# A change to a kernel

A Trainium2 kernel in raw Bass. Each change is traced through the code before it is run; then its result is given, and at the end why.

## The inputs

From the reference program:

~~~python
D_MODEL = 2048
BATCH = 1
SEQ = 128
DEPTH = 1
DEC_BATCH = 1
DEC_SEQ = 128
PAST_LEN = 128
GRID_W = 64
GLA_W = D_MODEL // 2
CONV_W = D_MODEL - GLA_W
GLA_HEADS = 4
DV_HEAD = GLA_W // GLA_HEADS
DK_HEAD = DV_HEAD // 2
GLA_DK = GLA_HEADS * DK_HEAD
GATE_RANK = 16
GATE_TAU = 16.0
CHUNK = 64
CONV_K = 31
N_EXPERTS = 16
N_GROUPS = 4
EXPERTS_PER_GROUP = N_EXPERTS // N_GROUPS
TOP_K = 2
MOE_FF = D_MODEL // 2
EXPERT_BLOCK = 128
DEEPNORM_ALPHA = (2 * DEPTH) ** 0.25
DEEPNORM_BETA = (8 * DEPTH) ** -0.25
EPS = 1e-5
V_START = 2 * GLA_DK
V_END = V_START + GLA_W
SPLIT_POINTS = (GLA_DK, 2 * GLA_DK, V_END, V_END + GLA_W, V_END + GLA_W + GATE_RANK, V_END + GLA_W + 2 * GATE_RANK)
IN_COLS = SPLIT_POINTS[-1] + 2 * CONV_W
kernel_name = 'hybrid_gla_conformer_moe_diffusion_step'
~~~

The reference program's inputs, by name, type and shape:

~~~text
x_prompt: float32 [1, 128, 2048]
x_sample: float32 [1, 128, 2048]
state_gla: float32 [1, 1, 2, 4, 128, 256]
c: float32 [1, 2048]
c_ctx: float32 [2048]
w_mod: float32 [1, 2048, 12288]
b_mod: float32 [1, 12288]
w_in: float32 [1, 2048, 5152]
w_gate_up: float32 [1, 2, 16, 512]
b_gate: float32 [1, 2, 512]
gla_norm_g: float32 [1, 1024]
w_dw: float32 [1, 31, 1024]
b_dw: float32 [1, 1024]
conv_ln_g: float32 [1, 1024]
conv_ln_b: float32 [1, 1024]
w_out: float32 [1, 2048, 2048]
ln1_g: float32 [1, 2048]
ln1_b: float32 [1, 2048]
ln2_g: float32 [1, 2048]
ln2_b: float32 [1, 2048]
w_router: float32 [2048, 16]
b_router: float32 [16]
w_e_gate: float32 [1, 16, 2048, 1024]
w_e_up: float32 [1, 16, 2048, 1024]
w_e_down: float32 [1, 16, 1024, 2048]
~~~

## The kernel

This version passes the check below. Parts that the changes do not touch are left out, as marked.

~~~python
from contextlib import ExitStack
import concourse.bass as bass
from concourse import mybir
ALU = mybir.AluOpType
ACT = mybir.ActivationFunctionType
F32 = mybir.dt.float32
I32 = mybir.dt.int32
U32 = mybir.dt.uint32
AX = mybir.AxisListType
P = 128
G = 2
D = 2048
KT = D // P
BANK = 512
NQ = D // BANK
# ... lines 16 to 23 stand in the diff
RANK = 16
NE, NGRP, PER = 16, 4, 4
FF = 1024
FT = FF // P
# ... lines 28 to 31 left out
SLOTS = 8
UNIT = 2048
# ... lines 34 to 39 left out
U_BANKS = (5, 6, 0, 5)
BACK_BANKS = ((6, 0), (1, 6))
H2T_BANKS = (0, 1, 2, 7)
STEP_UNITS = 24
# ... lines 44 to 56 stand in the diff
                y_prompt, y_sample, new_state):
    with ExitStack() as ctx:
        def sb(name, shape, dt=F32):
            return ctx.enter_context(nc.sbuf_tensor(name, shape, dt))
        def sem(name):
            return ctx.enter_context(nc.semaphore(name))
        ps = [ctx.enter_context(nc.psum_tensor(f"bank{i}", [P, BANK], F32)) for i in range(8)]
        ring = sb("ring", [P, SLOTS, UNIT])
        xres = sb("xres", [P, G, D])
# ... lines 66 to 72 stand in the diff
        gcol = sb("gcol", [P, 3, CC])
        tapT = sb("tapT", [P, CC, 32])
        wr = sb("wr", [P, KT, NE])
        br = sb("br", [P, NE])
        bcol = sb("bcol", [P, 2, NQ, NQ])
        modcol = sb("modcol", [P, 2, NQ, NQ, 2])
        decay = sb("decay", [P, 2, 2, HEADS])
# ... lines 80 to 86 stand in the diff
            for d in dims:
                n *= d
            v = t[:, at:at + n]
            if len(dims) == 2:
                return v.rearrange("p (a b) -> p a b", a=dims[0])
            if len(dims) == 3:
                return v.rearrange("p (a b c) -> p a b c", a=dims[0], b=dims[1])
            return v
# ... lines 95 to 104 left out
        taprow = part(arena, 4096, 1024)
        posb = part(arena, 6144, D)
        rows = arena[0:88, 8192:8192 + P]
        h2 = part(arena, 0, G, D)
# ... lines 109 to 119 stand in the diff
        qTt = part(work, 3072, 2, HEADS, P)
        smid = part(work, 4096, 2, HEADS, DV)
        sig = part(work, 4096, G, 1024)
# ... lines 123 to 125 left out
        modpart = part(work, 0, 2, BANK)
        grelu = part(work, 0, 2, BANK)
        segrow = part(work, 3072, BANK)
# ... lines 129 to 149 stand in the diff
        used = sem("weights_used")
        s_zero = sem("zeroed")
        s_const, s_rows, s_tap, s_wz, s_wgu, s_s0, s_wr, s_bmod, s_ln, s_lnb, s_ln2 = [
            sem(n) for n in ("const_in", "rows_in", "taps_in", "wz_in", "wgu_in", "s0_in", "router_in",
                             "bmod_in", "ln1_in", "ln1_bcast_in", "ln2_bcast_in")]
        s_x = [sem("x_prompt_in"), sem("x_sample_in")]
        silu_c = sem("cond_silu")
        rows_ps, tap_ps, cond_rdy, tap_rdy, xpos = [sem(n) for n in (
            "rows_ps", "tap_ps", "cond_ready", "tap_ready", "pos_added")]
        xT_ps, xT_ev, part_ev, col_ps, bcol_rdy, col_rdy, h_dve, h_act = [sem(n) for n in (
            "xT_ps", "xT_evacuated", "modpart_evacuated", "modcol_ps", "bcol_ready", "modcol_ready",
            "h1_prompt", "h1_sample")]
        seg_out, seg_add, seg_dve = [sem(n) for n in ("seg_out", "seg_added", "seg_evacuated")]
        z_ps, z_ev, gate_ps, gate_out, gate_rdy = [sem(n) for n in (
            "z_ps", "z_evacuated", "gate_ps", "gate_out", "gate_ready")]
        ev = [sem(f"pass{i}_evacuated") for i in range(PASSES_IN)]
        uT_ps, uT_ev, conv_c, back_ps, back_var, back_sd, back_ev = [sem(n) for n in (
            "uT_ps", "uT_evacuated", "conv_chain", "conv_back_ps", "conv_var", "conv_sd", "conv_normed")]
        a_ps, a_exp, a_rdy, at_ps, at_ev, kv_ps, kv_ev, kv2_ps, o_ps, o_sq, o_rdy = [sem(n) for n in (
            "decays_ps", "decays_exp", "qk_decayed", "attn_ps", "attn_masked", "kv_ps", "state_mid", "kv2_ps",
            "o_ps", "o_rms", "o_ready")]
        fin_rdy, state_out = sem("final_state_ready"), sem("state_out")
        yT_ps, yT_ev, cT_ps, cT_ev = [sem(n) for n in ("yT_ps", "yT_evacuated", "cT_ps", "cT_evacuated")]
        g1_in, mod2_in, row2 = [sem(n) for n in ("g1_broadcast", "ln1_mod_broadcast", "ln1_mod_rows")]
        m_ev, ln_v, ln_s, xn_rdy, h2_rdy, h2T_ps, h2T_v, h2T_s, lg_ps = [sem(n) for n in (
            "m_evacuated", "ln1_var", "ln1_sd", "x_normed", "h2_ready", "h2T_ps", "h2T_dve", "h2T_act", "logits_ps")]
# ... lines 176 to 189 stand in the diff
        def pass_bank(p, i):
            return (4 * p + i) % 7
        def pass_end(p):
# ... lines 193 to 219 stand in the diff
            n = 0
            def unit(dst, src):
                nonlocal n
                if n >= SLOTS:
                    sp.wait_ge(used, n - SLOTS + 1)
                sp.dma_start(dst, src).then_inc(slot[n % SLOTS], 16)
# ... lines 226 to 252 left out
            def expert(t, e):
                for i in range(STEP_UNITS):
                    sl = i % SLOTS
                    r = i // 2
                    if i < 16:
                        w = w_e_gate if i % 2 == 0 else w_e_up
                        src = w[0, e, r * 256:(r + 1) * 256, :].rearrange("(i p) n -> p i n", i=2)
                        dst = ring[:, sl, :].rearrange("p (i n) -> p i n", i=2)
                    else:
                        src = w_e_down[0, e, (i - 16) * P:(i - 15) * P, :]
                        dst = ring[:, sl, :]
                    sp.wait_ge(used, t * STEP_UNITS + (PRE_UNITS + i - SLOTS + 1))
                    sp.dma_start(dst, src).then_inc(slot[sl], 16)
# ... lines 266 to 269 left out
            with sp.Fori(0, MAX_EXTRA) as j:
                go = sp.value_load(steps[0:1, 3, bass.ds(j + NE, 1)], min_val=0, max_val=1)
# ... lines 272 to 275 left out
        def _(pool):
# ... lines 277 to 283 left out
            def add_segment(s):
                pool.wait_ge(seg_out, s - 1)
                nc.gpsimd.tensor_tensor(modrow[:, s - 2, :], modrow[:, s - 2, :], segrow, ALU.add).then_inc(seg_add, 1)
            gates(1)
            pool.wait_ge(s_bmod, 32)
            add_segment(2)
            gates(0)
# ... lines 291 to 301 stand in the diff
                nc.gpsimd.tensor_tensor(xres[:, g, :], xres[:, g, :], lng, ALU.mult).then_inc(pch, 1)
            for g in range(G):
                pool.wait_ge(pch, g + 1)
                nc.gpsimd.tensor_tensor(xres[:, g, :], xres[:, g, :], lnb, ALU.add).then_inc(x1_rdy, 1)
# ... lines 306 to 319 stand in the diff
            pool.wait_ge(t_gain, 1)
            nc.gpsimd.tensor_tensor(acc[:, 0, :], acc[:, 0, :], lnb, ALU.add).then_inc(t_out[0], 1)
        @block.scalar
        def _(act):
            n = 0
            def link(ins):
                nonlocal n
# ... lines 327 to 333 stand in the diff
            act.dma_start(rows[32:40, :], r128(gla_norm_g[0])).then_inc(s_rows, 16)
            act.dma_start(rows[40:48, :], r128(conv_ln_g[0])).then_inc(s_rows, 16)
            act.dma_start(rows[48:56, :], r128(conv_ln_b[0])).then_inc(s_rows, 16)
            act.dma_start(rows[56:88, :], r128(b_mod[0, 0:2 * D])).then_inc(s_rows, 16)
            act.dma_start(taprow[0:TAPS, :], w_dw[0]).then_inc(s_tap, 16)
            act.dma_start(taprow[TAPS:TAPS + 1, :], b_dw).then_inc(s_tap, 16)
            act.dma_start(xres[:, 0, :], x_prompt[0]).then_inc(s_x[0], 16)
            act.dma_start(xres[:, 1, :], x_sample[0]).then_inc(s_x[1], 16)
# ... lines 342 to 344 left out
            for g in range(G):
                act.dma_start(modrow[g:97 + g:32, :, :], mod_rows[:, 2:6, :]).then_inc(s_bmod, 16)
            for i, w in enumerate((ln1_g, ln1_b)):
                for g in range(G):
                    act.dma_start(lnrow[g:97 + g:32, i, :], w[0].rearrange("(q j) -> q j", q=NQ)).then_inc(s_ln, 16)
# ... lines 350 to 373 left out
            def gates(g, banks):
                if g == 0:
                    act.wait_ge(gate_rdy, 2)
                for d in range(2):
                    dst = gg[:, g, d, :]
# ... lines 379 to 432 left out
            def broadcast(dst, place, signal):
                for g in range(G):
                    for q in range(NQ):
                        r = 32 * q + g
                        act.dma_start(dst[:, g, q * BANK:(q + 1) * BANK],
                                      modrow[r:r + 1, place, :].unsqueeze(1).broadcast_to([1, P, BANK])).then_inc(signal, 16)
# ... lines 439 to 454 left out
            act.wait_ge(h2_rdy, 2)
            act.dma_start(lng, ln1_g[0].partition_broadcast(P)).then_inc(s_lnb, 16)
            act.dma_start(lnb, ln1_b[0].partition_broadcast(P)).then_inc(s_lnb, 16)
            act.wait_ge(lmax, 1)
# ... lines 459 to 504 stand in the diff
                                     bias=small[:, 63:64]).then_inc(t_sd, 1)
            act.wait_ge(t_out[0], 1)
            act.dma_start(y_prompt[0], acc[:, 0, :]).then_inc(out_s, 16)
            for i in range(2):
                cs = slice(i * D // 2, (i + 1) * D // 2)
                act.wait_ge(t_out[1], i + 1)
                act.dma_start(y_sample[0, :, cs], acc[:, 1, cs]).then_inc(out_s, 16)
            act.wait_ge(out_s, 48)
        @block.tensor
        def _(pe):
            n = 0
            mm = nc.tensor.matmul
            tr = nc.tensor.transpose
            def arrive():
                pe.wait_ge(slot[n % SLOTS], 16 * (n // SLOTS + 1))
            pe.wait_ge(s_const, 16)
            pe.wait_ge(s_rows, 96)
            pe.wait_ge(silu_c, 1)
            tr(ps[6][:, 0:88], rows[:, :], ident[0:88, 0:88]).then_inc(rows_ps, 1)
# ... lines 524 to 558 left out
            def wide_pass(bank, us=range(PASS_UNITS), before=None, after=None):
                nonlocal n
                for u in us:
                    arrive()
                    for i in range(2):
                        kt = 2 * u + i
                        for k in range(4):
                            if before and kt == 0:
                                before(k)
                            g, hf = divmod(k, 2)
# ... lines 569 to 578 left out
            for b in range(8):
# ... lines 580 to 584 left out
                for i in range(4):
                    kt = 4 * (b % 4) + i
# ... lines 587 to 746 left out
            for i in range(G * 8):
                g, kt = divmod(i, 8)
# ... lines 749 to 756 left out
            for g in range(G):
                pe.wait_ge(h2_rdy, g + 1)
                for b in range(4):
                    if g:
                        pe.wait_ge((h2T_v, h2T_s)[b % 2], b // 2 + 1)
                    for i in range(4):
                        kt = 4 * b + i
# ... lines 764 to 773 left out
                last.then_inc(lg_ps, 1)
# ... lines 775 to 779 left out
            mm(ps[5][:, NE:2 * NE], ones, s_g[0], start=False, stop=True)
            mm(ps[5][:, 32:48], ones, s_g[0], start=True, stop=False)
            last = mm(ps[5][:, 32:48], ones, s_g[1], start=False, stop=True)
# ... lines 783 to 883 stand in the diff
            v = nc.vector
            def link(ins):
                nonlocal n
                n += 1
                ins.then_inc(dch, 1)
                dve.wait_ge(dch, n)
# ... lines 890 to 917 left out
            for qb in range(NQ):
# ... lines 919 to 924 left out
                for j in range(NQ):
                    kt = NQ * qb + j
# ... lines 927 to 930 left out
            for i in range(4):
                g, hf = divmod(i, 2)
                dve.wait_ge(ev[0], i + 1)
                cs = slice(hf * BANK, (hf + 1) * BANK)
# ... lines 935 to 942 left out
            for c0 in range(0, CC, 2):
                for k in range(TAPS):
                    for cc in (c0, c0 + 1):
                        src = uT[:, cc, :, k:k + P]
# ... lines 947 to 1030 left out
            for p in range(2):
                dve.wait_ge(used, PRE_UNITS - SEG_UNITS + (p - 1) * PASS_UNITS)
                for g in range(G):
                    for hf in range(2):
                        q = 2 * p + hf
                        cs = slice(q * BANK, (q + 1) * BANK)
                        ins = v.tensor_tensor(g1b[:, g, cs], ps[4 * p + 2 * g + hf][:, :], g1b[:, g, cs], ALU.mult)
                        ins.then_inc(m_ev, 1)
                        dve.wait_ge(m_ev, 4 * p + 2 * g + hf + 1)
                        link(v.scalar_tensor_tensor(xres[:, g, cs], xres[:, g, cs], ALPHA, g1b[:, g, cs], ALU.mult, ALU.add))
                        v.bn_stats(stats[:, g, q, :], xres[:, g, cs]).then_inc(dch, 1)
# ... lines 1042 to 1045 left out
            for g in range(G):
# ... lines 1047 to 1052 left out
                v.scalar_tensor_tensor(h2[:, g, :], h2[:, g, :], small[:, 42 + g:43 + g], B2b[:, g, :],
                                       ALU.mult, ALU.add).then_inc(h2_rdy, 1)
                for b in range(2):
                    dve.wait_ge(h2T_ps, 4 * g + 2 * b + 1)
                    v.tensor_copy(hT[:, 8 * b:8 * b + 4, g * P:(g + 1) * P],
                                  ps[H2T_BANKS[2 * b]][:, :].rearrange("p (k t) -> p k t", k=4)).then_inc(h2T_v, 1)
# ... lines 1059 to 1065 stand in the diff
            f3 = lambda i: rt[:, i, 0:32].rearrange("p (a b) -> p a b", b=PER)
            f8 = lambda i: rt[:, 13, 8 * i:8 * i + 8]
            b4 = lambda a: a.unsqueeze(2).broadcast_to([P, a.shape[1], PER])
            bN = lambda a: a.unsqueeze(2).broadcast_to([P, G, NE])
            g16 = lambda i: rt[:, i, 0:32].rearrange("p (g e) -> p g e", g=G)
            dve.wait_ge(s_wr, 32)
            dve.wait_ge(lg_ps, 2)
# ... lines 1073 to 1102 left out
            link(v.tensor_scalar(f(7), f(7), -1.0, None, ALU.add))
            ex = lambda i: extra[:, i, :].rearrange("p (j e) -> p j e", j=MAX_EXTRA)
            exs = lambda i: extra[:, i, 0:MAX_EXTRA]
            jn = lambda a: a.unsqueeze(1).broadcast_to([P, MAX_EXTRA, NE])
# ... lines 1107 to 1116 stand in the diff
                    link(v.tensor_copy(rt[:, b, 0:sh], rt[:, a, 0:sh]))
                    link(v.tensor_tensor(rt[:, b, sh:width], rt[:, a, sh:width], rt[:, a, 0:width - sh], ALU.add))
# ... lines 1119 to 1224 stand in the diff
                    dve.wait_ge(t_sd, 1)
                    link(v.reciprocal(small[:, 42:43], small[:, 40:41]))
                    v.tensor_scalar(acc[:, 0, :], acc[:, 0, :], small[:, 36:37], small[:, 42:43],
                                    ALU.subtract, ALU.mult).then_inc(t_nrm, 1)
            dve.wait_ge(s_ln2, 32)
            dve.wait_ge(t_sd, 2)
            link(v.reciprocal(small[:, 43:44], small[:, 41:42]))
            for i in range(2):
                cs = slice(i * D // 2, (i + 1) * D // 2)
# ... lines 1234 to 1240 left out
def _constants():
# ... lines 1242 to 1246 left out
    t[:, C_INCF:C_INCF + P] = np.where(same & (s <= m), -1 / TAU, 0.0)
    t[:, C_RESTF:C_RESTF + P] = np.where(same & (s > m), -1 / TAU, 0.0)
    t[:, C_INCB:C_INCB + P] = np.where(same & (s >= m), -1 / TAU, 0.0)
# ... lines 1250 to 1265 stand in the diff
    pr = (tok // 64).astype(np.float32)[:, None] * omega
    pc = (tok % 64).astype(np.float32)[:, None] * omega
    pos = np.concatenate([np.sin(pr), np.cos(pr), np.sin(pc), np.cos(pc)], axis=-1).astype(np.float32)
    return t, pos
def kernel(**inputs):
# ... lines 1271 to 1276 left out
    table, pos = _constants()
# ... lines 1278 to 1287 left out
~~~

## The check

Each version is built for the chip and then run in the instruction-level simulator with its race detector on. The run must end, and the outputs must be finite and agree with the reference within bounds. A version can fail by a data race, a semaphore race, a deadlock, NaN or inf, wrong values, a read of memory that it has not written, or a refusal by the build. The simulator fills memory that was never written with NaN and refuses most reads of bytes that still belong to an earlier tile. The race detector takes semaphore waits and drains, with what follows from them, as order. Queue order serves between TensorE's matmuls and transposes, except in the row-tile case below; on another engine it does not order a compute instruction's write after an earlier compute instruction's read, whatever the distance. It also counts as data races, when nothing orders them, two engines on one PSUM bank and 32-partition quadrant, reads included; two matmuls from different row tiles of one tiling mode into one bank and quadrant; and two Pool instructions in which different Q7 cores both read or both write the same 16 partitions, the cores being counted from each operand's start partition. A wait on an engine's compute instruction covers its earlier compute instructions. Most reads of SBUF or PSUM bytes last written under another tensor's name are refused, padding included.

## Change 1, to the kernel above

~~~diff
--- before.py
+++ after.py
@@ -16,8 +16,7 @@
 HEADS, DK, DV = 4, 128, 256
 HALF = 64
 CAP = 128
-BLK = 32
-NBLK = CAP // BLK
+ONE, TWO = 32, 64
 CONV_W = 1024
 CC = CONV_W // P
 TAPS, PAD = 31, 15
@@ -44,13 +43,15 @@
 PRE_UNITS = 6 * SEG_UNITS + (PASSES_IN + 2) * PASS_UNITS
 MAX_EXTRA = G * P * 2 // (CAP + 1)
 NSTEP = NE + MAX_EXTRA
-C_ID, C_INCF, C_RESTF, C_INCB, C_RESTB, C_BEFORE, C_ONES, C_IOTA, C_SEL = [P * i for i in range(9)]
+C_ID, C_INCF, C_RESTF, C_INCB, C_RESTB, C_BEFORE, C_ONES, C_SEL = [P * i for i in range(8)]
 C_SUM = C_SEL + 8 * P
 C_KEY = C_SUM + 2
 C_J = C_KEY + 32
 C_EXP = C_J + 16 * MAX_EXTRA
-C_OFF = C_EXP + NSTEP + 1
-C_END = C_OFF + NSTEP + 1
+C_E = C_EXP + NSTEP + 1
+C_FOLD = C_E + NE
+C_TAB = C_FOLD + 64
+C_END = C_TAB + 4 * P
 def hybrid_step(nc, x_prompt, x_sample, state_gla, c, c_ctx, w_mod, b_mod, w_in, w_gate_up, b_gate,
                 gla_norm_g, w_dw, b_dw, conv_ln_g, conv_ln_b, w_out, ln1_g, ln1_b, ln2_g, ln2_b,
                 w_router, b_router, w_e_gate, w_e_up, w_e_down, table, pos,
@@ -66,7 +67,7 @@
         hT = sb("hT", [P, KT, G * P])
         arena = sb("arena", [P, 5 * 2048])
         work = sb("work", [P, 10720])
-        const = sb("const", [P, C_END])
+        const = sb("const", [P, C_TAB])
         modrow = sb("modrow", [P, 4, BANK])
         lnrow = sb("lnrow", [P, 2, BANK])
         condT = sb("condT", [P, KT, 32])
@@ -80,7 +81,7 @@
         small = sb("small", [P, 64])
         stats = sb("stats", [P, G, NQ, 6])
         rt = sb("rt", [P, 14, 32])
-        extra = sb("extra", [P, 10, NE * MAX_EXTRA])
+        extra = sb("extra", [P, 4, NE * MAX_EXTRA])
         steps = sb("steps", [P, 5, NSTEP + 1], I32)
         def part(t, at, *dims):
             n = 1
@@ -109,11 +110,7 @@
         acc = part(arena, 4096, G, D)
         g2b = part(arena, 0, G, D)
         g1b = part(arena, 4096, G, D)
-        wsel = part(arena, 8192, G, CAP)
-        wselT = part(arena, 8448, G, P)
-        hTm = part(arena, 8704, NBLK, 2, P)
-        hTf = part(arena, 8704, FT, P)
-        wselN = part(arena, 9728, G, P)
+        yf = part(arena, 8192, D)
         kTt = part(work, 0, 2, HEADS, P)
         kdec = part(work, 1024, 2, BANK)
         attnT = part(work, 2048, 2, HEADS, P)
@@ -129,21 +126,24 @@
         G2b = part(work, 0, G, D)
         B2b = part(work, 4096, G, D)
         XT = part(work, 0, KT, CAP)
-        ye = part(work, 2048, NBLK, BANK)
-        hs = part(work, 8704, 2, 256)
-        hh = part(work, 9216, 2, 256)
-        hs1, hh1 = part(work, 8704, BANK), part(work, 9216, BANK)
-        sel = part(work, 9728, G, CAP)
-        yf = part(hT[:, :, :].rearrange("p k t -> p (k t)"), 0, D)
+        hs = part(work, 2048, 2, BANK)
+        hh = part(work, 3072, 2, BANK)
         lng = part(work, 4096, D)
         lnb = part(work, 6144, D)
         junk = part(work, 8192, BANK)
+        hT8 = part(work, 8192, FT, P)
+        hTs = part(work, 8192, 4, 2 * ONE)
+        places = part(work, 9216, 4 * P)
+        sel = part(work, 9728, G, CAP)
+        wsel = part(work, 9984, G, CAP)
+        wselT = part(work, 10240, G, P)
         ident = const[:, C_ID:C_ID + P]
         incl = [const[:, C_INCF:C_INCF + P], const[:, C_INCB:C_INCB + P]]
         rest = [const[:, C_RESTF:C_RESTF + P], const[:, C_RESTB:C_RESTB + P]]
         before = const[:, C_BEFORE:C_BEFORE + P]
         ones = const[:, C_ONES:C_ONES + P]
-        iota = const[:, C_IOTA:C_IOTA + P]
+        experts = const[:, C_E:C_E + NE]
+        fold = const[:, C_FOLD:C_FOLD + 64]
         pick = lambda g, q: const[:, C_SEL + (2 * q + g) * P:C_SEL + (2 * q + g + 1) * P]
         key4 = const[:, C_KEY:C_KEY + 32]
         slot = [sem(f"slot{i}") for i in range(SLOTS)]
@@ -176,14 +176,13 @@
         lmax, lexp, sel_rdy, rk_ps, tab_rdy = [sem(n) for n in (
             "logit_max", "logit_exp", "selected", "rank_ps", "steps_ready")]
         dch, ach = sem("dve_chain"), sem("act_chain")
-        st_onehot, st_sel, st_gath, st_wTp, st_wN, st_wT, st_xv = [sem(n) for n in (
-            "step_onehot", "step_weights", "step_gather_ps", "step_wT_ps", "step_wN", "step_wT", "step_x")]
-        st_cmb, st_add = sem("step_combine_ps"), sem("step_added")
-        bk_hs, bk_h, bk_hTp, bk_hT, bk_y, bk_yf = [sem(n) for n in (
-            "block_silu", "block_h", "block_hT_ps", "block_hT", "block_y", "block_y_by_slot")]
-        x1_rdy, added, g2_ps, g2_ev, t_g2f, t_base, t_mul, t_var, t_sd, t_nrm, t_gain, out_s = [sem(n) for n in (
-            "x1_ready", "all_but_last_step_added", "g2_ps", "g2_evacuated", "tail_g2_f", "tail_base",
-            "tail_last_g2_f", "tail_var", "tail_sd", "tail_normed", "tail_gained", "out_done")]
+        st_sel, st_gath, st_wTp, st_wN, st_xv, st_cmb, st_add = [sem(n) for n in (
+            "step_selected", "step_gather_ps", "step_wT_ps", "step_wT", "step_x", "step_combine_ps", "step_added")]
+        bk_a, bk_v, bk_hTp, bk_hT, bk_y = [sem(n) for n in (
+            "block_gate", "block_up", "block_hT_ps", "block_hT", "block_y")]
+        s_tab = sem("places_in")
+        x1_rdy, added, g2_ps, g2_ev, t_var, t_sd, t_nrm, t_gain, out_s = [sem(n) for n in (
+            "x1_ready", "all_steps_added", "g2_ps", "g2_evacuated", "tail_var", "tail_sd", "tail_normed", "tail_gained", "out_done")]
         t_out = [sem("y_prompt_ready"), sem("y_sample_ready")]
         pch = sem("pool_chain")
         wmod2, win2, wout2 = w_mod[0], w_in[0], w_out[0]
@@ -193,27 +192,20 @@
             return 2 * SEG_UNITS + PASS_UNITS + 2 * PASS_UNITS * p - (1 if p else 0)
         def seg_slice(q):
             return slice(32 * q, 32 * q + 32)
-        def for_steps(eng, expert, blocks, full):
-            def step(t):
-                nb = eng.value_load(steps[0:1, 1, bass.ds(t, 1)], min_val=1, max_val=NBLK)
-                b0 = eng.value_load(steps[0:1, 2, bass.ds(t, 1)], min_val=0, max_val=NBLK * NSTEP)
-                expert(t, b0)
-                for v in range(1, NBLK + 1):
-                    with eng.If(nb == v):
-                        if v < NBLK:
-                            blocks(t, b0, v)
-                        else:
-                            full(t, b0)
+        def for_steps(eng, head, one, two, four):
             eng.wait_ge(tab_rdy, 1)
-            with eng.Fori(0, NE) as e:
-                step(e)
-            eng.wait_ge(tab_rdy, 2)
-            total = eng.value_load(steps[0:1, 4, 0:1], min_val=NE, max_val=NSTEP)
-            with eng.If(total > NE):
-                with eng.Fori(0, MAX_EXTRA) as j:
-                    go = eng.value_load(steps[0:1, 3, bass.ds(j + NE, 1)], min_val=0, max_val=1)
-                    with eng.If(go > 0):
-                        step(j + NE)
+            with nc.Fori(0, NSTEP, 1, engines=bass.OrderedEngineSet([eng.engine]), head_slot={eng.engine: 0}) as t:
+                go = eng.value_load(steps[0:1, 3, bass.ds(t, 1)], min_val=0, max_val=1)
+                with eng.If(go > 0):
+                    size = eng.value_load(steps[0:1, 1, bass.ds(t, 1)], min_val=1, max_val=3)
+                    head(t)
+                    with eng.If(size < 2):
+                        one(t)
+                    with eng.If(size == 2):
+                        two(t)
+                    with eng.If(size > 2):
+                        four(t)
+                    eng.wait_ge(tab_rdy, 2)
         block = ctx.enter_context(nc.Block())
         @block.sync
         def _(sp):
@@ -291,11 +283,6 @@
             add_segment(3)
             pool.wait_ge(ln_v, 2)
             nc.gpsimd.memset(acc, 0.0).then_inc(st_add, 8)
-            nc.gpsimd.memset(wselT, 0.0).then_inc(st_wT, 1)
-            pool.wait_ge(h2_rdy, 2)
-            nc.gpsimd.memset(ye, 0.0).then_inc(bk_y, 1)
-            pool.wait_ge(lg_ps, 2)
-            nc.gpsimd.memset(yf, 0.0).then_inc(bk_yf, 64)
             pool.wait_ge(xn_rdy, 2)
             pool.wait_ge(s_lnb, 32)
             for g in range(G):
@@ -306,14 +293,6 @@
             for g in range(G):
                 pool.wait_ge(x1_rdy, g + 1)
                 nc.gpsimd.tensor_scalar(xres[:, g, :], xres[:, g, :], ALPHA, None, ALU.mult).then_inc(pch, 1)
-            pool.wait_ge(added, 1)
-            for q in range(NQ):
-                cs = slice(q * BANK, (q + 1) * BANK)
-                pool.wait_ge(g2_ev, NQ + q + 1)
-                nc.gpsimd.tensor_tensor(acc[:, 1, cs], acc[:, 1, cs], g2b[:, 1, cs], ALU.mult).then_inc(t_g2f, 1)
-                pool.wait_ge(t_g2f, q + 1)
-                pool.wait_ge(pch, 2 * G)
-                nc.gpsimd.tensor_tensor(acc[:, 1, cs], acc[:, 1, cs], xres[:, 1, cs], ALU.add).then_inc(t_base, 1)
             pool.wait_ge(s_ln2, 32)
             pool.wait_ge(t_nrm, 1)
             nc.gpsimd.tensor_tensor(acc[:, 0, :], acc[:, 0, :], lng, ALU.mult).then_inc(t_gain, 1)
@@ -327,7 +306,7 @@
                 n += 1
                 ins.then_inc(ach, 1)
                 act.wait_ge(ach, n)
-            act.dma_start(const[:, :], table).then_inc(s_const, 16)
+            act.dma_start(const[:, :], table[:, 0:C_TAB]).then_inc(s_const, 16)
             r128 = lambda a: a.rearrange("(k p) -> k p", p=P)
             act.dma_start(rows[0:16, :], r128(c_ctx)).then_inc(s_rows, 16)
             act.dma_start(rows[16:32, :], r128(c[0])).then_inc(s_rows, 16)
@@ -459,46 +438,41 @@
             for g in range(G):
                 nc.scalar.activation(rt[:, 1, g * NE:(g + 1) * NE], rt[:, 0, g * NE:(g + 1) * NE], ACT.Exp,
                                      bias=small[:, 44 + g:45 + g], accum_out=small[:, 48 + g:49 + g]).then_inc(lexp, 1)
-            def expert(t, b0):
+            def head(t):
                 pass
-            def blocks(t, b0, v):
+            def up_done(t):
                 act.wait_ge(used, t * STEP_UNITS + (PRE_UNITS + 16))
-                for b in range(v):
-                    if b >= 2:
-                        act.wait_ge(bk_h, b0 + (b - 1))
-                    nc.scalar.activation(hs[:, b % 2, :], ps[b][:, 0:256], ACT.Silu).then_inc(bk_hs, 1)
-                act.wait_ge(st_cmb, t * 8 + 8)
-                act.wait_ge(st_wN, t + 1)
-                nc.scalar.copy(wselT, wselN).then_inc(st_wT, 1)
+            def down_done(t):
                 act.wait_ge(used, t * STEP_UNITS + (PRE_UNITS + 24))
-                act.wait_ge(bk_yf, b0 * 64 + 64)
-                for b in range(v):
-                    nc.scalar.copy(ye[:, b, :], ps[4 + b][:, :]).then_inc(bk_y, 1)
-                    act.wait_ge(bk_y, b0 + (b + 2))
-                    for q in range(4):
-                        act.dma_start(yf[seg_slice(b), q * BANK:(q + 1) * BANK],
-                                      ye[seg_slice(q), b, :]).then_inc(bk_yf, 16)
-            def full(t, b0):
-                act.wait_ge(used, t * STEP_UNITS + (PRE_UNITS + 16))
+            def one(t):
+                up_done(t)
+                nc.scalar.copy(hs[:, 0, :], ps[0][:, :]).then_inc(bk_a, 1)
+                act.wait_ge(bk_hTp, t * 2 + 1)
+                nc.scalar.activation(hs[:, 1, 0:256], ps[4][:, 0:256], ACT.Silu).then_inc(bk_a, 1)
+                down_done(t)
+                nc.scalar.copy(yf[:, 0:BANK], ps[6][:, :]).then_inc(bk_y, 4)
+            def two(t):
+                up_done(t)
+                nc.scalar.activation(hs[:, 0, :], ps[0][:, :], ACT.Silu).then_inc(bk_a, 2)
+                down_done(t)
+                nc.scalar.copy(yf[:, 0:BANK], ps[5][:, :]).then_inc(bk_y, 2)
+            def four(t):
+                up_done(t)
                 for hf in range(2):
-                    if hf:
-                        act.wait_ge(bk_h, b0 + 2)
-                    nc.scalar.activation(hs1, ps[hf][:, :], ACT.Silu).then_inc(bk_hs, 2)
-                act.wait_ge(st_cmb, t * 8 + 8)
-                act.wait_ge(st_wN, t + 1)
-                nc.scalar.copy(wselT, wselN).then_inc(st_wT, 1)
-                act.wait_ge(used, t * STEP_UNITS + (PRE_UNITS + 24))
+                    nc.scalar.activation(hs[:, hf, :], ps[hf][:, :], ACT.Silu).then_inc(bk_a, 1)
+                down_done(t)
                 for q in range(2):
-                    nc.scalar.copy(yf[:, q * BANK:(q + 1) * BANK], ps[4 + q][:, :]).then_inc(bk_y, 2)
-            for_steps(act, expert, blocks, full)
+                    nc.scalar.copy(yf[:, q * BANK:(q + 1) * BANK], ps[4 + q][:, :]).then_inc(bk_y, 1)
+            act.wait_ge(yT_ev, 4)
+            act.dma_start(places, table[:, C_TAB:C_END]).then_inc(s_tab, 16)
+            for_steps(act, head, one, two, four)
+            act.wait_ge(x1_rdy, 2)
+            act.dma_start(lng, ln2_g[0].partition_broadcast(P)).then_inc(s_ln2, 16)
+            act.dma_start(lnb, ln2_b[0].partition_broadcast(P)).then_inc(s_ln2, 16)
             for j in range(G * NQ):
                 g, q = divmod(j, NQ)
-                if j == NQ:
-                    act.wait_ge(x1_rdy, 2)
-                    act.dma_start(lng, ln2_g[0].partition_broadcast(P)).then_inc(s_ln2, 16)
-                    act.dma_start(lnb, ln2_b[0].partition_broadcast(P)).then_inc(s_ln2, 16)
                 act.wait_ge(g2_ps, j + 1)
-                nc.scalar.copy(g2b[:, g, q * BANK:(q + 1) * BANK], ps[4 + j % 2][:, :]).then_inc(g2_ev, 1)
+                nc.scalar.copy(g2b[:, g, q * BANK:(q + 1) * BANK], ps[j][:, :]).then_inc(g2_ev, 1)
             for g in range(G):
                 act.wait_ge(t_var, g + 1)
                 nc.scalar.activation(small[:, 40 + g:41 + g], small[:, 37 + 2 * g:38 + 2 * g], ACT.Sqrt,
@@ -783,101 +757,89 @@
             last.then_inc(rk_ps, 1)
             def unit_in(t, i):
                 pe.wait_ge(slot[i % SLOTS], t * 48 + 16 * (PRE_UNITS // SLOTS + i // SLOTS + 1))
-            def expert(t, b0):
-                pe.wait_ge(st_onehot, t * 2 + 2)
-                pe.wait_ge(st_add, t * 8 + 8)
+            def head(t):
+                pe.wait_ge(st_sel, t + 1)
                 for kt in range(KT):
+                    if kt % 4 == 0:
+                        pe.wait_ge(st_add, t * 8 + (kt // 4 + 1))
                     for g in range(G):
                         last = mm(ps[kt // 4][:, (kt % 4) * P:(kt % 4 + 1) * P],
                                   h2[:, g, kt * P:(kt + 1) * P], sel[:, g, :], start=(g == 0), stop=(g == 1))
                     if kt % 4 == 3:
                         last.then_inc(st_gath, 1)
-                pe.wait_ge(st_sel, t + 1)
-                pe.wait_ge(bk_y, b0 + 1)
+                pe.wait_ge(st_add, t * 8 + 8)
                 for g in range(G):
                     last = tr(ps[4][:, g * P:(g + 1) * P], wsel[:, g, :], ident)
                 last.then_inc(st_wTp, 1)
                 pe.wait_ge(st_xv, t * 4 + 4)
-                pe.wait_ge(st_wN, t + 1)
-            def combine_one(j):
-                g, q = divmod(j, NQ)
-                mm(ps[q][:, :], wselT[:, g, :], yf[:, q * BANK:(q + 1) * BANK], start=True, stop=True).then_inc(st_cmb, 1)
-            def combine(t, b0):
-                pe.wait_ge(bk_yf, b0 * 64 + 64)
-                pe.wait_ge(bk_y, b0 + 1)
-                pe.wait_ge(st_wT, t + 1)
-                for j in range(G * NQ):
-                    if j >= NQ:
-                        pe.wait_ge(st_add, t * 8 + (j + 5))
-                    combine_one(j)
-            def blocks(t, b0, v):
-                for i in range(16):
-                    unit_in(t, i)
-                    for k in range(2):
-                        kt = 2 * (i // 2) + k
-                        for b in range(v):
-                            for q in range(4):
-                                last = mm(ps[b][seg_slice(q), (i % 2) * 256:(i % 2 + 1) * 256], XT[:, kt, b * BLK:(b + 1) * BLK],
-                                          ring[:, i % SLOTS, k * 1024 + q * 256:k * 1024 + (q + 1) * 256],
-                                          start=(i == 0 and k == 0), stop=(kt == KT - 1), skip_group_check=True)
-                    last.then_inc(used, 1)
-                for b in range(v):
-                    pe.wait_ge(bk_h, b0 + (b + 1))
-                    for j in range(2):
-                        last = tr(ps[4 + b][:, j * P:(j + 1) * P], hh[:, b % 2, j * P:(j + 1) * P], ident)
-                    last.then_inc(bk_hTp, 1)
-                combine(t, b0)
-                pe.wait_ge(bk_hT, b0 + v)
-                for i in range(FT):
-                    unit_in(t, 16 + i)
-                    for b in range(v):
-                        lhsT = hTm[:, b, i % 2, BLK * (i // 2):BLK * (i // 2 + 1)]
-                        for q in range(4):
-                            last = mm(ps[4 + b][seg_slice(q), :], lhsT, ring[:, i, q * BANK:(q + 1) * BANK],
-                                      start=(i == 0), stop=(i == FT - 1))
-                    last.then_inc(used, 1)
-            def full(t, b0):
+            def up(t, rows, place):
                 for i in range(16):
                     unit_in(t, i)
                     for k in range(2):
                         kt = 2 * (i // 2) + k
                         for hf in range(2):
-                            last = mm(ps[2 * (i % 2) + hf][:, :], XT[:, kt, :],
+                            bank, at, first = place(i % 2, k, hf)
+                            last = mm(ps[bank][at:at + rows, :], XT[:, kt, 0:rows],
                                       ring[:, i % SLOTS, k * 1024 + hf * BANK:k * 1024 + (hf + 1) * BANK],
-                                      start=(kt == 0), stop=(kt == KT - 1))
+                                      start=(i < 2 and first), stop=(i >= 14 and k == 1))
                     last.then_inc(used, 1)
-                for hf in range(2):
-                    pe.wait_ge(bk_h, b0 + (2 * hf + 2))
-                    for j in range(4):
-                        last = tr(ps[4 + hf][:, j * P:(j + 1) * P], hh1[:, j * P:(j + 1) * P], ident)
-                    last.then_inc(bk_hTp, 2)
-                combine(t, b0)
-                pe.wait_ge(bk_hT, b0 + 4)
+            def down(t, rows, weights, place):
+                pe.wait_ge(bk_hT, t * 2 + 2)
                 for i in range(FT):
                     unit_in(t, 16 + i)
                     for q in range(NQ):
-                        last = mm(ps[4 + q][:, :], hTf[:, i, :], ring[:, i, q * BANK:(q + 1) * BANK],
+                        bank, at = place(q)
+                        last = mm(ps[bank][at:at + rows, :], weights(i), ring[:, (16 + i) % SLOTS, q * BANK:(q + 1) * BANK],
                                   start=(i == 0), stop=(i == FT - 1))
                     last.then_inc(used, 1)
+                pe.wait_ge(bk_y, t * 4 + 4)
+            def one(t):
+                up(t, ONE, lambda s, k, hf: (s, 64 * k + 32 * hf, True))
+                pe.wait_ge(st_wN, t + 1)
+                pe.wait_ge(bk_a, t * 2 + 1)
+                for c in range(4):
+                    last = mm(ps[4][:, c * 64:(c + 1) * 64], hs[:, 0, c * P:(c + 1) * P], fold, start=True, stop=True)
+                last.then_inc(bk_hTp, 1)
+                pe.wait_ge(bk_v, t * 2 + 2)
+                for c in range(4):
+                    last = mm(ps[5][:, c * 64:(c + 1) * 64], hh[:, 0, c * P:(c + 1) * P], fold, start=True, stop=True)
+                last.then_inc(bk_hTp, 1)
+                down(t, ONE, lambda i: hTs[:, i % 4, ONE * (i // 4):ONE * (i // 4 + 1)], lambda q: (6, ONE * q))
+                for j in range(G * NQ):
+                    g, q = divmod(j, NQ)
+                    r = slice(ONE * q, ONE * q + ONE)
+                    mm(ps[j][:, :], wselT[r, g, :], yf[r, 0:BANK], start=True, stop=True).then_inc(st_cmb, 1)
+            def two(t):
+                up(t, TWO, lambda s, k, hf: (s, 64 * hf, k == 0))
+                pe.wait_ge(st_wN, t + 1)
+                pe.wait_ge(bk_v, t * 2 + 2)
+                for c in range(4):
+                    last = tr(ps[4][:, c * P:(c + 1) * P], hh[:, 0, c * P:(c + 1) * P], ident)
+                last.then_inc(bk_hTp, 2)
+                down(t, TWO, lambda i: hT8[:, i % 4, TWO * (i // 4):TWO * (i // 4 + 1)], lambda q: (5 + q // 2, TWO * (q % 2)))
+                for j in range(G * NQ):
+                    g, q = divmod(j, NQ)
+                    r = slice(TWO * (q % 2), TWO * (q % 2) + TWO)
+                    mm(ps[j][:, :], wselT[r, g, :], yf[r, (q // 2) * BANK:(q // 2 + 1) * BANK],
+                       start=True, stop=True).then_inc(st_cmb, 1)
+            def four(t):
+                up(t, P, lambda s, k, hf: (2 * s + hf, 0, k == 0))
+                pe.wait_ge(st_wN, t + 1)
+                for hf in range(2):
+                    pe.wait_ge(bk_v, t * 2 + hf + 1)
+                    for c in range(4):
+                        last = tr(ps[4 + hf][:, c * P:(c + 1) * P], hh[:, hf, c * P:(c + 1) * P], ident)
+                    last.then_inc(bk_hTp, 1)
+                down(t, P, lambda i: hT8[:, i, :], lambda q: (4 + q, 0))
+                for j in range(G * NQ):
+                    g, q = divmod(j, NQ)
+                    mm(ps[j][:, :], wselT[:, g, :], yf[:, q * BANK:(q + 1) * BANK], start=True, stop=True).then_inc(st_cmb, 1)
             pe.wait_ge(seg_dve, 2)
-            for_steps(pe, expert, blocks, full)
-            tl = pe.value_load(steps[0:1, 4, 0:1], min_val=NE, max_val=NSTEP)
-            bl = pe.value_load(steps[0:1, 4, 1:2], min_val=NE, max_val=NBLK * NSTEP)
-            pe.wait_ge(bk_y, bl + 1)
-            for g in range(G):
-                for q in range(NQ):
-                    j = NQ * g + q
-                    if j >= 2:
-                        pe.wait_ge(g2_ev, j - 1)
-                    mm(ps[4 + j % 2][:, :], pick(g, q), modrow[:, 3, :], start=True, stop=True).then_inc(g2_ps, 1)
-                if g == 0:
-                    pe.wait_ge(st_add, tl * 8 + 8)
-                    pe.wait_ge(bk_yf, bl * 64 + 64)
-                    pe.wait_ge(st_wT, tl + 1)
-                for q in range(NQ):
-                    if g:
-                        pe.wait_ge(t_mul, q + 1)
-                    combine_one(NQ * g + q)
+            for_steps(pe, head, one, two, four)
+            pe.wait_ge(added, 1)
+            for j in range(G * NQ):
+                g, q = divmod(j, NQ)
+                mm(ps[j][:, :], pick(g, q), modrow[:, 3, :], start=True, stop=True).then_inc(g2_ps, 1)
         @block.vector
         def _(dve):
             n = 0
@@ -1059,7 +1021,8 @@
             for g in range(G):
                 v.tensor_scalar(xres[:, g, :], xres[:, g, :], small[:, 36 + 2 * g:37 + 2 * g],
                                 small[:, 42 + g:43 + g], ALU.subtract, ALU.mult).then_inc(xn_rdy, 1)
-            link(v.memset(steps[:, 2, 0:1], 0))
+            link(v.memset(steps[:, 1, :], 3))
+            link(v.memset(steps[:, 2, :], 3 * P))
             link(v.memset(steps[:, 3, 0:NE], 1))
             link(v.tensor_copy(steps[:, 0, :], const[:, C_EXP:C_EXP + NSTEP + 1]))
             f = lambda i: rt[:, i, 0:32]
@@ -1107,10 +1070,6 @@
             jrow = const[:, C_J:C_J + NE * MAX_EXTRA].rearrange("p (j e) -> p j e", j=MAX_EXTRA)
             cnt, ov = rt[:, 9, 0:NE], rt[:, 9, NE:2 * NE]
             link(v.tensor_copy(cnt, ps[5][:, 32:48]))
-            def block_count(dst, src, base):
-                link(v.tensor_scalar(dst, src, base + BLK + 0.5, 1.0, ALU.is_gt, ALU.add))
-                for k in range(2, NBLK):
-                    link(v.scalar_tensor_tensor(dst, src, base + k * BLK + 0.5, dst, ALU.is_gt, ALU.add))
             def prefix(a, b, width):
                 sh = 1
                 while sh < width:
@@ -1119,106 +1078,85 @@
                     a, b, sh = b, a, 2 * sh
                 return a
             by_step = lambda a: a.rearrange("p (g e) -> p e g", g=NGRP)
-            block_count(rt[:, 10, 0:NE].rearrange("p (e g) -> p e g", g=NGRP), by_step(cnt), 0.0)
-            link(v.tensor_copy(steps[:, 1, 0:NE], rt[:, 10, 0:NE]))
-            v.tensor_copy(steps[:, 2, 1:NE + 1], rt[:, prefix(10, 11, NE), 0:NE]).then_inc(tab_rdy, 1)
+            over = rt[:, 10, 0:NE].rearrange("p (e g) -> p e g", g=NGRP)
+            link(v.tensor_scalar(over, by_step(cnt), ONE + 0.5, None, ALU.is_gt))
+            link(v.scalar_tensor_tensor(over, by_step(cnt), TWO + 0.5, over, ALU.is_gt, ALU.add))
+            link(v.tensor_scalar(steps[:, 1, 0:NE], rt[:, 10, 0:NE], 1.0, None, ALU.add))
+            v.tensor_scalar(steps[:, 2, 0:NE], rt[:, 10, 0:NE], float(P), None, ALU.mult).then_inc(tab_rdy, 1)
             def extra_steps():
                 link(v.tensor_scalar(ov, cnt, CAP + 0.5, None, ALU.is_gt))
                 link(v.tensor_copy(rt[:, 11, 0:NE], ov))
                 cum = rt[:, prefix(11, 12, NE), 0:NE]
                 link(v.tensor_tensor(ex(0), jn(cum), jrow, ALU.is_le))
                 link(v.tensor_reduce(exs(1), ex(0), AX.X, ALU.add))
-                link(v.tensor_tensor(ex(2), jn(iota[:, 0:NE]), exs(1).unsqueeze(2).broadcast_to([P, MAX_EXTRA, NE]),
-                                     ALU.is_equal))
-                link(v.tensor_tensor(ex(2), ex(2), jn(cnt), ALU.mult))
-                link(v.tensor_reduce(exs(3), ex(2), AX.X, ALU.add))
-                link(v.memset(rt[:, 10, :], 0.0))
-                link(v.tensor_copy(rt[:, 10, 0:NE], steps[:, 1, 0:NE]))
-                block_count(rt[:, 10, NE:NSTEP], exs(3), float(CAP))
-                link(v.tensor_copy(steps[:, 1, NE:NSTEP], rt[:, 10, NE:NSTEP]))
-                link(v.tensor_copy(exs(7), rt[:, 10, NE:NSTEP]))
-                blocks_to = rt[:, prefix(10, 11, NSTEP), 0:NSTEP]
-                link(v.tensor_copy(steps[:, 2, NE + 1:NSTEP + 1], blocks_to[:, NE:NSTEP]))
                 link(v.tensor_scalar(steps[:, 0, NE:NSTEP], exs(1), NE - 1.0, None, ALU.min))
-                link(v.tensor_scalar(steps[:, 3, NE:NSTEP], exs(1), NE - 0.5, None, ALU.is_lt))
-                link(v.tensor_scalar(exs(5), exs(1), NE - 0.5, None, ALU.is_lt))
-                link(v.tensor_reduce(extra[:, 6, 0:1], exs(5), AX.X, ALU.add))
-                link(v.tensor_scalar(steps[:, 4, 0:1], extra[:, 6, 0:1], float(NE), None, ALU.add))
-                link(v.tensor_tensor(exs(5), exs(5), exs(7), ALU.mult))
-                link(v.tensor_reduce(extra[:, 6, 1:2], exs(5), AX.X, ALU.add))
-                v.tensor_tensor(steps[:, 4, 1:2], extra[:, 6, 1:2], blocks_to[:, NE - 1:NE], ALU.add).then_inc(tab_rdy, 1)
-                dve.wait_ge(tab_rdy, 2)
-            def select(t, e):
+                v.tensor_scalar(steps[:, 3, NE:NSTEP], exs(1), NE - 0.5, None, ALU.is_lt).then_inc(tab_rdy, 1)
+            def select(t, e, place):
                 for g in range(G):
-                    v.tensor_scalar(sel[:, g, :], iota, const[:, bass.ds(t + C_OFF, 1)],
-                                    rt[:, 7, bass.ds(e + g * NE, 1)], ALU.add, ALU.is_equal).then_inc(st_onehot, 1)
-                dve.wait_ge(st_onehot, t * 2 + 2)
+                    v.tensor_scalar(sel[:, g, :], place, rt[:, 7, bass.ds(e + g * NE, 1)], None, ALU.is_equal)
                 for g in range(G):
-                    last = v.tensor_scalar(wsel[:, g, :], sel[:, g, :], rt[:, 5, bass.ds(e + g * NE, 1)], None, ALU.mult)
+                    last = v.tensor_scalar(wsel[:, g, :], place, rt[:, 7, bass.ds(e + g * NE, 1)],
+                                           rt[:, 5, bass.ds(e + g * NE, 1)], ALU.is_equal, ALU.mult)
                 last.then_inc(st_sel, 1)
-            def expert(t, b0):
+            def select_next(t):
+                e = dve.value_load(steps[0:1, 0, bass.ds(t, 1)], min_val=0, max_val=NE - 1)
+                at = dve.value_load(steps[0:1, 2, bass.ds(t, 1)], min_val=0, max_val=3 * P)
+                select(t, e, places[:, bass.ds(at, P)])
+            def head(t):
                 for i in range(4):
                     dve.wait_ge(st_gath, t * 4 + (i + 1))
                     v.tensor_copy(XT[:, 4 * i:4 * i + 4, :],
                                   ps[i][:, :].rearrange("p (k s) -> p k s", k=4)).then_inc(st_xv, 1)
                 dve.wait_ge(st_wTp, t + 1)
-                dve.wait_ge(st_wT, t + 1)
-                v.tensor_copy(wselN, ps[4][:, 0:256].rearrange("p (g t) -> p g t", g=G)).then_inc(st_wN, 1)
-                nxt = dve.value_load(steps[0:1, 0, bass.ds(t + 1, 1)], min_val=0, max_val=NE - 1)
-                select(t + 1, nxt)
-            def blocks(t, b0, nb):
-                for b in range(nb):
-                    dve.wait_ge(bk_hs, b0 + (b + 1))
-                    if b >= 2:
-                        dve.wait_ge(bk_hTp, b0 + (b - 1))
-                    v.tensor_tensor(hh[:, b % 2, :], hs[:, b % 2, :], ps[b][:, 256:512], ALU.mult).then_inc(bk_h, 1)
-                    if b >= 1:
-                        hT_out(b0, b - 1)
-                hT_out(b0, nb - 1)
-                add(t)
-            def full(t, b0):
-                for hf in range(2):
-                    dve.wait_ge(bk_hs, b0 + (2 * hf + 2))
-                    if hf:
-                        dve.wait_ge(bk_hTp, b0 + 2)
-                    v.tensor_tensor(hh1, hs1, ps[2 + hf][:, :], ALU.mult).then_inc(bk_h, 2)
-                    dve.wait_ge(bk_hTp, b0 + (2 * hf + 2))
-                    v.tensor_copy(hTf[:, 4 * hf:4 * hf + 4, :],
-                                  ps[4 + hf][:, :].rearrange("p (j t) -> p j t", j=4)).then_inc(bk_hT, 2)
-                add(t)
-                dve.wait_ge(used, t * STEP_UNITS + (PRE_UNITS + 24))
-                for q in range(2, 4):
-                    v.tensor_copy(yf[:, q * BANK:(q + 1) * BANK], ps[4 + q][:, :]).then_inc(bk_yf, 128)
+                v.tensor_copy(wselT, ps[4][:, 0:256].rearrange("p (g t) -> p g t", g=G)).then_inc(st_wN, 1)
+                select_next(t + 1)
             def add(t):
                 for j in range(8):
                     g, q = divmod(j, 4)
                     cs = slice(q * BANK, (q + 1) * BANK)
                     dve.wait_ge(st_cmb, t * 8 + (j + 1))
-                    v.tensor_tensor(acc[:, g, cs], ps[q][:, :], acc[:, g, cs], ALU.add).then_inc(st_add, 1)
-            def hT_out(b0, b):
-                dve.wait_ge(bk_hTp, b0 + (b + 1))
-                v.tensor_copy(hTm[:, b], ps[4 + b][:, 0:256].rearrange("p (j t) -> p j t", j=2)).then_inc(bk_hT, 1)
-            select(0, 0)
+                    v.tensor_tensor(acc[:, g, cs], ps[j][:, :], acc[:, g, cs], ALU.add).then_inc(st_add, 1)
+            def one(t):
+                dve.wait_ge(used, t * STEP_UNITS + (PRE_UNITS + 16))
+                v.tensor_copy(hh[:, 0, :], ps[1][:, :]).then_inc(bk_v, 2)
+                dve.wait_ge(bk_hTp, t * 2 + 2)
+                dve.wait_ge(bk_a, t * 2 + 2)
+                v.tensor_tensor(hTs, hs[:, 1, 0:256].rearrange("p (c s) -> p c s", c=4),
+                                ps[5][:, 0:256].rearrange("p (c s) -> p c s", c=4), ALU.mult).then_inc(bk_hT, 2)
+                add(t)
+            def two(t):
+                dve.wait_ge(bk_a, t * 2 + 2)
+                v.tensor_tensor(hh[:, 0, :], hs[:, 0, :], ps[1][:, :], ALU.mult).then_inc(bk_v, 2)
+                dve.wait_ge(bk_hTp, t * 2 + 2)
+                v.tensor_copy(hT8[:, 0:4, :], ps[4][:, :].rearrange("p (c s) -> p c s", c=4)).then_inc(bk_hT, 2)
+                dve.wait_ge(used, t * STEP_UNITS + (PRE_UNITS + 24))
+                v.tensor_copy(yf[:, BANK:2 * BANK], ps[6][:, :]).then_inc(bk_y, 2)
+                add(t)
+            def four(t):
+                for hf in range(2):
+                    dve.wait_ge(bk_a, t * 2 + hf + 1)
+                    v.tensor_tensor(hh[:, hf, :], hs[:, hf, :], ps[2 + hf][:, :], ALU.mult).then_inc(bk_v, 1)
+                for hf in range(2):
+                    dve.wait_ge(bk_hTp, t * 2 + hf + 1)
+                    v.tensor_copy(hT8[:, 4 * hf:4 * hf + 4, :],
+                                  ps[4 + hf][:, :].rearrange("p (c s) -> p c s", c=4)).then_inc(bk_hT, 1)
+                dve.wait_ge(used, t * STEP_UNITS + (PRE_UNITS + 24))
+                for q in range(2, 4):
+                    v.tensor_copy(yf[:, q * BANK:(q + 1) * BANK], ps[4 + q][:, :]).then_inc(bk_y, 1)
+                add(t)
+            dve.wait_ge(s_tab, 16)
+            select_next(0)
             extra_steps()
-            for_steps(dve, expert, blocks, full)
+            for_steps(dve, head, one, two, four)
             v.memset(small[:, 62:63], 0.0).then_inc(added, 1)
-            for q in range(NQ):
-                cs = slice(q * BANK, (q + 1) * BANK)
-                dve.wait_ge(g2_ev, q + 1)
-                link(v.tensor_tensor(acc[:, 0, cs], acc[:, 0, cs], g2b[:, 0, cs], ALU.mult))
-                dve.wait_ge(pch, 2 * G)
-                link(v.tensor_tensor(acc[:, 0, cs], acc[:, 0, cs], xres[:, 0, cs], ALU.add))
-            tl = dve.value_load(steps[0:1, 4, 0:1], min_val=NE, max_val=NSTEP)
+            dve.wait_ge(pch, 2 * G)
             for g in range(G):
                 for q in range(NQ):
                     j = NQ * g + q
                     cs = slice(q * BANK, (q + 1) * BANK)
-                    if g:
-                        dve.wait_ge(t_base, q + 1)
-                    dve.wait_ge(st_cmb, tl * 8 + (j + 1))
-                    v.tensor_tensor(g2b[:, g, cs], ps[q][:, :], g2b[:, g, cs], ALU.mult).then_inc(t_mul, 1)
-                    dve.wait_ge(t_mul, j + 1)
-                    link(v.tensor_tensor(acc[:, g, cs], g2b[:, g, cs], acc[:, g, cs], ALU.add))
+                    dve.wait_ge(g2_ev, j + 1)
+                    link(v.tensor_tensor(acc[:, g, cs], acc[:, g, cs], g2b[:, g, cs], ALU.mult))
+                    link(v.tensor_tensor(acc[:, g, cs], acc[:, g, cs], xres[:, g, cs], ALU.add))
                     link(v.bn_stats(stats[:, g, q, :], acc[:, g, cs]))
                 v.bn_aggr(small[:, 36 + 2 * g:38 + 2 * g], stats[:, g, :, :]).then_inc(t_var, 1)
                 if g == 0:
@@ -1250,16 +1188,18 @@
     t[:, C_RESTB:C_RESTB + P] = np.where(same & (s < m), -1 / TAU, 0.0)
     t[:, C_BEFORE:C_BEFORE + P] = s < m
     t[:, C_ONES:C_ONES + P] = 1.0
-    t[:, C_IOTA:C_IOTA + P] = m
+    for i, (size, off) in enumerate(((ONE, 0), (TWO, 0), (CAP, 0), (CAP, CAP))):
+        t[:, C_TAB + i * P:C_TAB + (i + 1) * P] = m % size + off
+    t[:, C_E:C_E + NE] = np.arange(NE)
+    t[:, C_FOLD:C_FOLD + 64] = s % 64 == np.arange(64)[None, :]
     for q in range(NQ):
         for g in range(G):
             t[32 * q + g, C_SEL + (2 * q + g) * P:C_SEL + (2 * q + g + 1) * P] = 1.0
             t[32 * q + g, C_SUM + g] = 1.0
     t[:, C_KEY:C_KEY + 32] = np.tile([4, 3, 2, 1], 8)
     t[:, C_J:C_J + NE * MAX_EXTRA] = np.repeat(np.arange(MAX_EXTRA), NE)
-    t[:, C_EXP:C_OFF] = NE - 1
+    t[:, C_EXP:C_E] = NE - 1
     t[:, C_EXP:C_EXP + NE] = np.arange(NE).reshape(NGRP, PER).T.reshape(-1)
-    t[:, C_OFF:C_END] = CAP * (np.arange(NSTEP + 1) >= NE)
     nf = D // 4
     omega = np.float32(1.0) / np.power(np.float32(10000.0), np.arange(nf, dtype=np.float32) / np.float32(nf))
     tok = np.arange(P)
~~~

### Trace

1. The diff in order.
 - Constants: `BLK/NBLK` go and `ONE, TWO = 32, 64` come. The table loses iota and offsets, and gains `C_E`, `C_FOLD` and four place maps at `C_TAB`.
 - Buffers: `const` shrinks to `C_TAB`, `extra` to 4 rows. `yf` moves to arena 8192..10240. In `work`: `hs` 2048, `hh` 3072, `hT8/hTs` 8192, `places` 9216, `sel` 9728, `wsel` 9984, `wselT` 10240.
 - Semaphores: the `st_*`/`bk_*` sets are renamed, and `s_tab` is new.
 - `for_steps`: one loop over `NSTEP`, guarded by `steps[3]`, with size from `steps[1]`.
 - Pool: memsets and tail work go.
 - Scalar: bodies one/two/four, the `places` DMA, and g2 copies from banks 0..7.
 - Tensor: `head`, `up`, `down`, the three bodies, and combine into banks 0..7.
 - Vector: the table build, `select_next`, the bodies, and the tail.
 - `_constants`: fills place maps, `C_E` and `C_FOLD`.

2. Space in `work`: `hT8` is 8*128 = 1024, ending at 9216. `places` ends at 9728, `sel` at 9984, `wsel` at 10240 and `wselT` at 10496, below 10720. `yf` ends at 10240, exactly 5*2048. `hs` ends at 3072 and `hh` at 4096. No new part overlaps another that is live with it.

3. Does the `places` DMA overwrite bytes still in use? The Activation queue has already waited `h2_rdy` 2, raised by Vector after its convolution and norm work, and then `yT_ev` 4. Vector's earlier reads are covered by the `h2_rdy` wait. The width is 4*P = 512, matching `C_END - C_TAB`. Vector waits `s_tab` 16 before reading `places`. The remaining earlier users of 9216..9728 are on left-out lines.

4. Size one. The place map is m % 32, so a token's slot repeats in four 32-row blocks. `up` writes bank s at rows 64k+32hf: 0, 32, 64, 96, each its own quadrant. At i=0 and i=1 every quadrant gets its own start, and the clears are per bank and quadrant. Accumulation for k=0 never gets stop; the Trainium skill's PSUM page says the last flag has no observable effect. `fold` has ones where s%64 equals the column, so it adds the k=0 and k=1 halves and transposes: 64 columns are 32 slots of hf 0 and 32 of hf 1. For i=5, `hTs[:, 1, 32:64]` is chunk 1 of hf 1, rows 640..767 of FF. That is correct.

5. Combine of size one: `wselT[r,g,:]` and `yf[r,0:512]` both start at 32q, and output goes to `ps[4g+q]`. Could two row tiles hit one bank? j runs 0..7 with one matmul per bank, so no pair shares one. For size two, r starts at 0 or 64, again one matmul per bank.

6. Counts at t=0 and t=1.
 - `bk_a`: one gives 1+1, two gives 2, four gives 1+1, always 2 per step.
 - `bk_v`: 2, 2, 1+1. `bk_hTp`: 1+1, 2, 1+1. `bk_hT`: 2, 2, 1+1.
 - `bk_y`: 4; 2+2; 1+1+1+1; the wait is `t*4+4`, the full total.
 - `st_add`: the memset gives 8 and each step 8. PE waits 1..4 then 8 at t=0, 9..12 then 16 at t=1. The add of bank j=0 in step 0 raises 9, so bank 0 is free for step 1's gather.
 - `st_gath` 4, `st_xv` 4, `st_wTp` 1, `st_wN` 1, `st_sel` 1. No cycle appears: Vector's `select_next(t+1)` precedes PE's head(t+1).

7. WAR on operands. `sel` is rewritten after Vector waits `st_gath` t*4+4, `wsel` after `st_wTp` t+1, `wselT` after the previous step's `st_cmb` waits. `hs` in step t+1 is written after `used`, whose PE instructions followed `st_add`, after Vector's last read of `hs`. These close.

8. Table build. Rows: `link(v.memset(steps[:, 2, :], 3 * P))` puts 384 everywhere. Later:
 `v.tensor_scalar(steps[:, 2, 0:NE], rt[:, 10, 0:NE], float(P), None, ALU.mult).then_inc(tab_rdy, 1)`.
 This write signals `tab_rdy` and is not linked. For 16 entries, columns 0..15 take 0, 128 or 256.

9. Who reads `steps[2]` first on Vector? After function definitions, the next executed lines are `dve.wait_ge(s_tab, 16)` and `select_next(0)`. The latter does `dve.value_load(steps[0:1, 0, bass.ds(t, 1)] ...)` and `dve.value_load(steps[0:1, 2, bass.ds(t, 1)] ...)`. At t=0 the second reads `steps[0, 2, 0]`, a byte range just written in step 8. Row 0 was written under `link`, so the first load is closed.

10. Is some wait between? `dve.wait_ge(tab_rdy, 1)` stands in `for_steps`, reached only after `select_next(0)` and `extra_steps()`. `s_tab` counts a DMA issued by Activation after `yT_ev`; that queue does not wait `tab_rdy` before it. The preceding `link` wait covers instructions up to `steps[:, 1, 0:NE]`, not the last one. The old code called `select(0, 0)` with no load, and it needed no such order.

11. Could the engine's own order serve? The Trainium skill's Vector page says same-engine read-after-write is not safe without a semaphore, and its PSUM page says the sequencer waits only for dispatch of earlier engine instructions. The load goes to a sequencer register while the write is in the datapath. The load could still see 384, placing tokens by `m+128` and selecting the wrong ones for expert step 0. No drain is printed between.

12. Other loads: in the loop, all follow `tab_rdy` 1. `steps[3, t]` for t<16 was memset under link, and columns from 16 are read after `tab_rdy` 2 was waited at the end of a step. At t=15, `select_next(16)` comes after fifteen such waits. Those close.

13. Tail: PE waits `added` before writing banks 0..7, Activation copies bank j after `g2_ps` j+1, and `g2b` covers `h2` whose reads ended. Pool raises `pch` 2+2 = 4 = 2*G before Vector reads `xres`. Closed.

14. Weighing: counts, banks and layouts hold. The one open place is the load of `steps[0, 2, 0]` right after its unwaited write on Vector, present on every run. The forecast is a data race on SBUF, with wrong step-0 selection as its lesser form.

Verdict before the run: it fails with a data race (chance of passing: 13 in 100).

### Result

The version failed with a data race.

~~~text
RaceCondition: Single-core race (core 0)
READ(steps) without proper synchronization with prior op WRITE(steps) which is DVE instruction #447, but this READ is only synchronized with DVE instructions through #446.
Prior Instruction I-3990 : DVE TensorScalarPtr wait:S[dve_chain]>=75 out=[dt.int32@steps_set+40:[[100, 128], [1, 16]]] in=[dt.float32@rt_set+320:[[448, 128], [1, 16]], 128] op0=AluOpType.mult reverse0=False op1=AluOpType.bypass reverse1=False apply_transpose=False is_tensor_scalar_addr=False is_scalar_tensor_tensor=False is_tensor_tensor_scan=False negate_second_output=False  update:S[steps_ready]++1
Current Instruction I-4002 : DVE TensorLoad out=[R[DVE_tmp_load_steps_4001]] in=[dt.int32@steps_set+40:[[100, 1], [1, 1]]] 
~~~

## Trying a fix

Steps 8 to 11 found this fault: I-4002, the Vector load of `steps` at +40, is `select_next(0)`, ordered only through #446, while #447 (I-3990) writes those bytes. A repair needs `tab_rdy` 1 waited before that load; later loads already have it.

~~~diff
--- before.py
+++ after.py
@@ -1146,4 +1146,5 @@
                 add(t)
             dve.wait_ge(s_tab, 16)
+            dve.wait_ge(tab_rdy, 1)
             select_next(0)
             extra_steps()
~~~

The signal of `tab_rdy` rides on I-3990 itself, so waiting for 1 covers that write and everything before it on Vector. No count changes, and the wait cannot deadlock, since its increment stands earlier in the same queue. The remaining risk is what the race hid: the loop bodies, first of all the size-one sums for k = 0 that never get `stop`, and the left-out earlier users of `work`. A pass is likelier than not. Chance of passing: 72 in 100.

The patched version stopped with an error in the simulator.

~~~text
RuntimeError: Attempt to read from psum tensor bank0 but that data is in the middle of an accumulation group. 
~~~

### A second try, on top of the first

The run shows the first fault gone; another that it hid now shows. The message says `bank0` is read in the middle of an accumulation group. In `one`, `up` puts k = 0 at rows 0 and 32 and k = 1 at rows 64 and 96. All four get `start` at i = 0, yet `stop=(i >= 14 and k == 1)` closes only rows 64 to 127. Scalar then copies all of `ps[0]`; `ps[1]`, read by Vector, has the same slip at i = 15. Step 4 saw this and took the flag's lack of effect on the chip as enough, but the simulator tracks open groups. A repair must stop both k for size one only: in `two` and `four` k = 1 continues k = 0's group, so an earlier stop would be wrong there.

~~~diff
--- before.py
+++ after.py
@@ -782,5 +782,5 @@
                             last = mm(ps[bank][at:at + rows, :], XT[:, kt, 0:rows],
                                       ring[:, i % SLOTS, k * 1024 + hf * BANK:k * 1024 + (hf + 1) * BANK],
-                                      start=(i < 2 and first), stop=(i >= 14 and k == 1))
+                                      start=(i < 2 and first), stop=(i >= 14 and (k == 1 or rows == ONE)))
                     last.then_inc(used, 1)
             def down(t, rows, weights, place):
~~~

At i = 14 and i = 15 each of the four quadrants of banks 0 and 1 now gets its `stop` on its last matmul, before `used` lets Scalar and Vector read. Sizes two and four keep their flags, and no count or layout moves. The `down` and `fold` matmuls already stop. What remains is risk in later parts of the loop bodies and the tail that no run has reached; recounting their waits and slot maps shows no open place. Chance of passing: 79 in 100.

The patched version passed the check.

The run confirms both hunks together, and the run of the first try had already shown the wait removing the race; neither was tried on a chip. The wait cures the stale read at its source and adds no more order than that load needs. The added `stop` closes groups that really end there; on trn2 that flag has no observable effect, so this hunk serves the simulator's group tracking. The change keeps its three sizes and its single loop.

## Why change 1 failed

Two rules decide. The Trainium skill's Vector page says that the engine's own order does not make a same-engine read-after-write safe, and the check takes only semaphore waits and drains, with what follows from them, as order there. Before the change `select(0, 0)` loaded nothing, and the first loads stood behind `eng.wait_ge(tab_rdy, 1)`. A chip is exposed too: a stale 384 would choose the `m + 128` map for step 0; how often that happens was not measured.

The run's message gives the second: the simulator refuses a read of an open accumulation group. The old `stop=(kt == KT - 1)` closed the old chains of `full`; those of `blocks` had `skip_group_check=True`.

The trace in hindsight. Steps 8 to 11 decided the first fault and hold: they name the unlinked write, the early load, the irrelevant `s_tab` wait and the `tab_rdy` wait that comes too late.

Step 4 came upon the second fault and let it go. It saw that the k = 0 sums of size one get no `stop`, and rested on the PSUM page's statement that the flag has no observable effect. That holds on the chip, but the check runs in a simulator that tracks open groups. Step 14 is therefore wrong to call the load "the one open place"; the first fault hid the other.

Step 3 leaves earlier users of 9216..9728 to left-out lines. The patched version keeps that DMA and passes, which settles this for the simulator.

To carry over. When a change adds a `value_load`, or moves one ahead of the wait that used to cover it, check that a semaphore wait or a drain orders the load after the last write of the bytes that it reads, even where that same engine made the write. When it splits one accumulation into several, check that the first matmul in each bank and quadrant has `start`, and that no later `start` there falls while another group in that bank and quadrant still has matmuls to come. For the simulator, check also that each group gets its `stop` before it is read, even where the chip ignores that flag.
